# A change to a kernel

A Trainium2 kernel in raw Bass. Each change is traced through the code before it is run; then its result is given, and at the end why.

## The inputs

From the reference program:

~~~python
D_MODEL = 4096
BATCH = 1
SEQ = 512
DEPTH = 1
N_MEM = 256
D_MIX = D_MODEL
HEAD_DIM = 128
ATT_WIDTH = D_MIX // 2
ATT_HEADS = ATT_WIDTH // HEAD_DIM
ATT_KV_HEADS = 4
KV_WIDTH = ATT_KV_HEADS * HEAD_DIM
WINDOW = 128
BLOCK = 128
ROPE_THETA = 500000.0
ROT_DIM = HEAD_DIM // 4
LRU_WIDTH = D_MIX // 4
LRU_BLOCKS = 8
LRU_BLOCK_DIM = LRU_WIDTH // LRU_BLOCKS
CONV_WIDTH = 4
CONV_PAD = (2, 1)
LRU_C = 8.0
MEM_HEADS = 4
MEM_WIDTH = D_MIX // 4
MEM_HEAD_DIM = MEM_WIDTH // MEM_HEADS
EPS = 1e-6
SPLIT_WIDTHS = [ATT_WIDTH, KV_WIDTH, KV_WIDTH, LRU_WIDTH, MEM_WIDTH, ATT_WIDTH, LRU_WIDTH, MEM_WIDTH]
IN_WIDTH = sum(SPLIT_WIDTHS)
kernel_name = "hymba_bidir_swa_rglru_memxattn"
_drawn_inputs = setup_inputs
def setup_inputs(seed: int = 0) -> dict:
    key = jax.random.key(seed)
    ks = jax.random.split(key, 20)
    f32 = jnp.float32
    nrm = lambda k, shape, scale: jax.random.normal(k, shape, f32) * scale
    gain = lambda k, shape: 1.0 + 0.1 * jax.random.normal(k, shape, f32)
    u = jax.random.uniform(ks[11], (DEPTH, 2, LRU_WIDTH), f32, 0.9, 0.999)
    a0 = jnp.power(u, 1.0 / LRU_C)
    lam = jnp.log(a0) - jnp.log1p(-a0)
    return {
        "x": nrm(ks[0], (BATCH, SEQ, D_MODEL), 1.0),
        "mem": nrm(ks[1], (BATCH, N_MEM, D_MODEL), 1.0),
        "pre_norm_gain": gain(ks[2], (DEPTH, D_MODEL)),
        "w_in": nrm(ks[3], (DEPTH, D_MODEL, IN_WIDTH), D_MODEL ** -0.5),
        "att_sink": nrm(ks[4], (DEPTH, ATT_HEADS), 0.5),
        "conv_w": nrm(ks[5], (DEPTH, CONV_WIDTH, LRU_WIDTH), CONV_WIDTH ** -0.5),
        "conv_b": nrm(ks[6], (DEPTH, LRU_WIDTH), 0.02),
        "lru_w_a": nrm(ks[7], (DEPTH, 2, LRU_BLOCKS, LRU_BLOCK_DIM, LRU_BLOCK_DIM), LRU_BLOCK_DIM ** -0.5),
        "lru_b_a": nrm(ks[8], (DEPTH, 2, LRU_WIDTH), 0.02),
        "lru_w_x": nrm(ks[9], (DEPTH, 2, LRU_BLOCKS, LRU_BLOCK_DIM, LRU_BLOCK_DIM), LRU_BLOCK_DIM ** -0.5),
        "lru_b_x": nrm(ks[10], (DEPTH, 2, LRU_WIDTH), 0.02),
        "lru_lambda": lam,
        "mem_norm_gain": gain(ks[12], (DEPTH, D_MODEL)),
        "w_mem_kv": nrm(ks[13], (DEPTH, D_MODEL, 2 * MEM_WIDTH), D_MODEL ** -0.5),
        "att_out_gain": gain(ks[14], (DEPTH, ATT_WIDTH)),
        "lru_out_gain": gain(ks[15], (DEPTH, LRU_WIDTH)),
        "mem_out_gain": gain(ks[16], (DEPTH, MEM_WIDTH)),
        "w_out": nrm(ks[17], (DEPTH, D_MIX, D_MODEL), D_MIX ** -0.5),
        "post_norm_gain": gain(ks[18], (DEPTH, D_MODEL)),
    }
def setup_inputs(seed=0):
    import zlib
    import numpy as np
    out = dict(_drawn_inputs(seed))
    spreads = {}
    factors = {'att_sink': 8.0, 'lru_b_a': 38.373, 'lru_b_x': 23.35}
    for name, (base, spread) in spreads.items():
        noise = np.random.default_rng([zlib.crc32(name.encode()), seed]).standard_normal(out[name].shape)
        drawn = base * np.exp(spread * noise) if base else spread * noise
        out[name] = __import__('jax').numpy.asarray(drawn.astype(out[name].dtype))
    for name, factor in factors.items():
        out[name] = (out[name] * factor).astype(out[name].dtype)
    return out
~~~

## The kernel

This version passes the check below. Parts that the changes do not touch are left out, as marked.

~~~python
from contextlib import ExitStack, contextmanager
import numpy as np
import concourse.bass as bass
from concourse import mybir
F32 = mybir.dt.float32
F32R = mybir.dt.float32r
ALU = mybir.AluOpType
ACT = mybir.ActivationFunctionType
AX = mybir.AxisListType
P = 128
D_MODEL = 4096
SEQ = 512
N_MEM = 256
EPS = 1e-6
KT = D_MODEL // P
NT = 4
BW = NT * P
SB = SEQ // P
MB = N_MEM // P
HEADS = 16
# ... lines 21 to 23 left out
MEM_D = 256
MEM_SCALE = float(MEM_D) ** -0.5
# ... lines 26 to 29 left out
FIRST = 1
B_XLRU, B_K, B_V, B_Q, B_QMEM, B_Z, B_OUT, B_END = 4, 6, 7, 8, 12, 14, 22, 30
B_LRU, B_ATT, B_MEMATT = 6, 10, 14
RAW = 4
MEM_RAW = 8
B_MEM_END = 4
# ... lines 36 to 41 stand in the diff
PT_FIRST = (0, 1, 4, 7)
PT_AT = (0, 2, 5, 8)
G_MEM, G_PRE, G_OUT, N_GAINS = 0, 32, 64, 96
PAR = 88
C_CONVW, C_CONVB, C_BA, C_BX, C_LAM = 0, 32, 40, 56, 72
def hymba(nc, x, mem, pre_g, w_in, sink, conv_w, conv_b, w_a, b_a, w_x, b_x, lam, mem_g, w_mem,
          g_att, g_lru, g_mem, w_out, post_g, rope_cos, rope_sin, band_mask, identity, out):
    ctx = ExitStack()
    with ctx:
        def sem(name):
            return ctx.enter_context(nc.semaphore(name))
        used = {}
        def at(offset, name, shape, dt=F32):
            used[name] = offset + 32 * ((int(np.prod(shape[1:])) + 7) // 8)
            return nc.alloc_sbuf_tensor_at(name, shape, dt, offset=offset)
        class Region:
            def __init__(self, start, end):
                self.now, self.end = start, end
            def __call__(self, name, shape, dt=F32):
                t = at(self.now, name, shape, dt)
# ... lines 62 to 77 left out
        W = Region(LO + KT * SEQ * 4, top)
# ... lines 79 to 90 left out
        stage = W("stage", [P, NT, SEQ])
        sq_acc = W("sq_acc", [P, SEQ])
        sq_tmp = W("sq_tmp", [P, SEQ])
        at_side = W.now
        R = Region(at_side, top)
# ... lines 96 to 103 left out
        R.now = at_side + 20480
        m_rms = R("m_rms", [P, N_MEM])
        w_more = R("w_more", [P, MEM_RAW - RAW, BW])
        R = Region(at_side, top)
        r_bc = R("r_bc", [P, 3, SEQ])
        at_late = R.now
# ... lines 110 to 112 left out
        at_mixer = R.now
        R = Region(at_mixer, top)
# ... lines 115 to 124 left out
        R = Region(at_mixer, top)
        q_at, k_at, v_at = R.now, R.now + SEQ * 4, R.now + SEQ * 8
# ... lines 127 to 129 left out
        q_lo = at(q_at, "q_lo", [P, SEQ], F32R)
        k_lo = at(k_at, "k_lo", [P, SEQ], F32R)
        v_lo = at(v_at, "v_lo", [P, SEQ], F32R)
        R.now += 32
# ... lines 134 to 136 left out
        k_hi = R("k_hi", [P, SEQ], F32R)
        v_hi = R("v_hi", [P, SEQ], F32R)
        probs = R("probs", [P, 2, 3 * P])
        pt_hi = R("pt_hi", [P, 10, P], F32R)
# ... lines 141 to 158 stand in the diff
        g_hi = R("g_hi", [P, 2, SEQ], F32R)
        g_lo = R("g_lo", [P, 2, SEQ], F32R)
        o_buf = R("o_buf", [P, 2, SB, BW])
        post_row = R("post_row", [P, BW])
        o_ss = R("o_ss", [P, SB, 8])
        x_end = at(at_late, "x_end", [P, D_MODEL // 2])
        G = [ctx.enter_context(nc.psum_tensor(f"gemm{n}", [P, SEQ], F32)) for n in range(NT)]
        X = [ctx.enter_context(nc.psum_tensor(f"side{n}", [P, SEQ], F32)) for n in range(4)]
        def scratch(name, shape, dt=F32):
            return nc.dram_tensor(name, shape, dt, kind="Internal").ap()
        kvT = scratch("kvT", [4 * BW, N_MEM])
        projT = scratch("projT", [10 * BW, SEQ])
        yT = scratch("yT", [D_MODEL, SEQ])
# ... lines 172 to 178 left out
        proj_stored, y_stored, g_stored = sem("proj_stored"), sem("y_stored"), sem("g_stored")
# ... lines 180 to 193 left out
        scored, row_max, max_neg, sink_diff = (sem(n) for n in ("scored", "row_max", "max_neg", "sink_diff"))
# ... lines 195 to 197 left out
        y_out, y_sq, y_acc, y_free = sem("y_out"), sem("y_sq"), sem("y_acc"), sem("y_free")
        l_zero, l_xin, l_win, conv = (sem(n) for n in ("l_zero", "l_xin", "l_win", "conv"))
        l_mm, l_sig, l_exp, l_asq, l_ix = (sem(n) for n in ("l_mm", "l_sig", "l_exp", "l_asq", "l_ix"))
        l_neg, l_mult, l_b, l_scan, l_sum = (sem(n) for n in ("l_neg", "l_mult", "l_b", "l_scan", "l_sum"))
        mq_in, mk_in, mv_in = sem("mq_in"), sem("mk_in"), sem("mv_in")
        mq_hid, mq_lod, mk_hid, mk_lod = (sem(n) for n in ("mq_hid", "mq_lod", "mk_hid", "mk_lod"))
# ... lines 204 to 210 stand in the diff
        y_in = [sem(f"y_in{i}") for i in range(4)]
        acc_zero, post_in, o_sq, o_out = (sem(n) for n in ("acc_zero", "post_in", "o_sq", "o_out"))
        o_stored, o_free = sem("o_stored"), sem("o_free")
        passed = sem("passed")
# ... lines 215 to 217 left out
        def f32(ap):
            return ap.bitcast(F32)
# ... lines 220 to 223 left out
        def column(tile, i):
            return tile[:, i:i + 1] if isinstance(i, int) else tile[:, bass.ds(i, 1)]
        def m_lo_tile(k):
            return m_lo[:, k, :]
        def raw_slot(B, k, mem=False):
            if mem or (isinstance(B, int) and B < B_MEM_END):
# ... lines 230 to 240 left out
        def _(sp):
# ... lines 242 to 304 left out
            def lru_loads(B):
                def go(k):
                    for i, s in enumerate(TILE_AT):
                        if k == s:
                            t = (B - B_LRU) * 2 + i
                            sp.wait_ge(l_zero, 2)
                            sp.wait_ge(proj_stored, 64 * B - 64)
                            sp.wait_ge(conv, FIRST + 4 * t)
                            sp.dma_start(l_in[:, 2:2 + SEQ], projT[bass.ds(t * P, P), :]).then_inc(l_xin, 16)
# ... lines 314 to 323 left out
            def att_loads(B):
                def go(k):
                    g = B - B_ATT
                    if k == 0:
                        sp.wait_ge(proj_stored, 64 * B_Q)
# ... lines 329 to 331 left out
                        sp.wait_ge(scored, FIRST + 16 * g)
                        sp.dma_start(k_raw[:, :], projT[bass.ds(g * P + 2 * BW, P), :]).then_inc(k_in, 16)
                    for i, s in enumerate(HEAD_AT):
                        if k == (1 if i == 0 else HEAD_AT[i - 1] + 9):
                            if i == 0:
                                sp.wait_ge(proj_stored, 64 * B - 64)
                            sp.wait_ge(scored, FIRST + 16 * g + 4 * i)
                            sp.dma_start(q_raw[:, :], projT[bass.ds(g * BW + (4 * BW + i * P), P), :])\
                              .then_inc(q_in, 16)
                    if k == 3:
                        sp.wait_ge(pv_done, FIRST + 4 * g)
                        sp.dma_start(v_raw[:, :], projT[bass.ds(g * P + 3 * BW, P), :]).then_inc(v_in, 16)
                return go
            with sp.Fori(B_ATT, B_ATT + 2) as B:
                w_block(B, w_in, B - B_Q, att_loads(B))
            with sp.Fori(B_ATT + 2, B_MEMATT) as B:
                w_block(B, w_in, B - 4, att_loads(B))
            def mem_loads(k):
                for h, s in enumerate(MEMHEAD_AT):
# ... lines 351 to 368 stand in the diff
                def go(k):
                    n = k - 9
                    if 0 <= n < NT:
                        if n == 0:
                            sp.wait_ge(y_stored, 16 * 32)
                        sp.wait_ge(g_mul, FIRST + 4 * (B - 15) + n)
                        if not (isinstance(B, int) and B == 15):
                            sp.wait_ge(g_norm, FIRST + 4 * (B - 15))
                        sp.wait_ge(g_lod, FIRST + 4 * (B - 15))
                        sp.dma_start(g_y[:, n, :], yT[bass.ds((B - 15) * BW + n * P, P), :]).then_inc(gy_in[n], 16)
                return go
            with sp.Fori(B_Z + 1, B_OUT - 1) as B:
                w_block(B, w_in, B - 4, gate_loads(B))
            def y_load(t):
                sp.wait_ge(unit_done, 32 * (B_OUT - 1) + t + 1)
                sp.wait_ge(g_stored, 128 * (t // NT + 1))
# ... lines 385 to 409 left out
            def fin_load(j, loaded):
# ... lines 411 to 414 left out
                sp.dma_start(o_fin[:, :, j * BW:(j + 1) * BW],
                             o_rows[:, j * BW:(j + 1) * BW].rearrange("(b p) n -> p b n", p=P)).then_inc(loaded, 16)
# ... lines 417 to 433 left out
        def _(pe):
# ... lines 435 to 455 left out
            def after_gate(B):
                def wait(n):
                    pe.wait_ge(z_held, 4 * (B - 1 - B_Z) + n + 1)
# ... lines 459 to 526 left out
            def attention(B):
                g = B - B_ATT
                def scores(h, i):
# ... lines 530 to 538 left out
                    pe.matmul(s, q_lo[:, q], k_hi[:, kk], start=False, stop=True).then_inc(scored, 1)
                def turn(h, i):
                    pe.wait_ge(normed, 4 * h + i + 1)
                    if i < 2:
                        pe.wait_ge(pt_lod, FIRST + 4 * h)
                        pe.wait_ge(y_sq, FIRST + LRU_TILES + h)
# ... lines 545 to 563 left out
                def go(k):
                    if k == 1:
# ... lines 566 to 568 left out
                        pe.wait_ge(y_sq, FIRST + LRU_TILES + 4 * g)
# ... lines 570 to 600 left out
            def mem_attention(k):
                if k == 0:
                    pe.wait_ge(y_acc, FIRST + 24)
# ... lines 604 to 606 left out
                for h, s in enumerate(MEMHEAD_AT):
                    if k == s + 9:
                        mem_values(h)
                for h, s in enumerate(MEMHEAD_AT):
                    if k == s + 1:
                        pe.wait_ge(mv_in, 16 * h + 16)
                        if h:
                            pe.wait_ge(mp_lod, 2 * h)
                        else:
                            pe.wait_ge(r_sqrt, 2)
                        for b in range(MB):
                            for t in range(2):
                                tr = pe.transpose(X[2][:, (2 * b + t) * P:(2 * b + t + 1) * P],
                                                  mv_raw[:, t * N_MEM + b * P:t * N_MEM + (b + 1) * P], ident[:, :])
                        tr.then_inc(mv_trd, 1)
# ... lines 622 to 628 stand in the diff
                            for t in range(2):
                                kk = slice(t * N_MEM, (t + 1) * N_MEM)
                                pe.matmul(o, mq_hi[:, t, q], mk_hi[:, kk], start=(i % 2 == 0 and t == 0), stop=False,
                                          skip_group_check=True)
                                pe.matmul(o, mq_hi[:, t, q], mk_lo[:, kk], start=False, stop=False,
                                          skip_group_check=True)
                                mm = pe.matmul(o, mq_lo[:, t, q], mk_hi[:, kk], start=False,
                                               stop=(t == 1), skip_group_check=True)
                            if i % 2:
                                mm.then_inc(m_scored, 1)
                    if k == s + 7:
                        pe.wait_ge(m_norm, SB * h + SB)
                        pe.wait_ge(mv_lod, h + 1)
                        for b in range(MB):
# ... lines 643 to 645 left out
                            tr.then_inc(mp_trd, 1)
            def mem_values(h):
                pe.wait_ge(mp_lod, 2 * h + 2)
                pe.wait_ge(m_exp, SB * h + SB)
                for t in range(2):
                    for b in range(MB):
                        v = slice(b * MEM_D + t * P, b * MEM_D + (t + 1) * P)
                        pe.matmul(X[t][:, :], mv_hi[:, v], mpt_hi[:, b, :], start=(b == 0), stop=False)
                        pe.matmul(X[t][:, :], mv_hi[:, v], mpt_lo[:, b, :], start=False, stop=False)
                        mm = pe.matmul(X[t][:, :], mv_lo[:, v], mpt_hi[:, b, :], start=False, stop=(b == MB - 1))
# ... lines 656 to 664 stand in the diff
                gemm(B, u_hi, u_lo_tile, bank_free=after_gate(B))
            def y_ready(k):
                if k % 8 == 0:
                    pe.wait_ge(y_in[k // 8], 256)
# ... lines 669 to 694 left out
        def _(act):
            start_counts(act, l_sig, x_ev, y_sq)
            def split(B, k):
# ... lines 698 to 701 left out
                act.copy(w_hi[:, k % RING, :], raw).then_inc(hi_ready, 1)
# ... lines 703 to 706 left out
            def evac(B, width=SEQ):
                for n in (0, 2):
                    act.wait_ge(tile_done, 3 * B + n + 1)
                    act.copy(stage[:, n, 0:width], G[n][:, 0:width]).then_inc(act_evac, 1)
            def body(B, side=None, before=None, evacuate=evac):
                for j in range(LEAD, KT + LEAD):
                    b, k = (B, j) if j < KT else (B + 1, j - KT)
                    if before:
                        before(j)
                    if not (isinstance(B, int) and B == B_END - 1 and j >= KT):
                        split(b, k)
                    if side:
                        side(j - LEAD)
                evacuate(B)
            def proj_evac(B, width=SEQ):
                act.wait_ge(proj_stored, 64 * B)
# ... lines 723 to 728 left out
            act.copy(gains[:, :], X[2][:, 0:N_GAINS]).then_inc(par_ready, 1)
# ... lines 730 to 747 left out
            def second_side(t):
                if t < 8 and t % 2 == 0:
                    x_square(4 + t // 2)
                if t == 9:
                    act.wait_ge(par_tr, 2)
                    act.copy(par[:, :], X[3][:, 0:PAR]).then_inc(par_ready, 1)
# ... lines 754 to 769 left out
            body(3, x_out(3), before=lambda j: u_part(j - KT) if j >= KT else None,
                 evacuate=lambda B: proj_evac(B, N_MEM))
# ... lines 772 to 777 left out
            with act.Fori(B_LRU, B_ATT) as B:
                def lru(t):
                    for i, s in enumerate(TILE_AT):
# ... lines 781 to 788 left out
                        for d in range(2):
                            if t == s + 7 + d:
                                act.wait_ge(l_scan, FIRST + 2 * T)
                                act.wait_ge(y_sq, FIRST + T)
# ... lines 793 to 800 left out
                        if t == s + 15:
                            act.wait_ge(l_sum, T + 1)
                            act.wait_ge(y_acc, FIRST + T)
                            act.activation(sq_tmp[:, :], l_y[:, :], ACT.Square).then_inc(y_sq, 1)
                body(B, lru, evacuate=proj_evac)
            def attention(B):
                g = B - B_ATT
                def go(t):
                    if t == 0:
                        act.wait_ge(k_in, 16 * g + 16)
                        act.wait_ge(l_sum, LRU_TILES)
                        act.wait_ge(scored, FIRST + 16 * g)
                        act.copy(k_hi[:, :], k_raw[:, :]).then_inc(k_hid, 1)
                    if t == 2:
                        act.wait_ge(v_trd, FIRST + g + 1)
                        act.wait_ge(pv_done, FIRST + 4 * g)
                        act.copy(v_hi[:, :], X[2][:, :]).then_inc(v_hid, 1)
                    for i, s in enumerate(HEAD_AT):
                        h = 4 * g + i
                        if t == s + 8:
                            act.wait_ge(pv_done, FIRST + h + 1)
                            act.wait_ge(y_free, FIRST + LRU_TILES + h)
                            act.copy(y_sb[:, :], X[2][:, :]).then_inc(y_out, 1)
                            act.wait_ge(y_acc, FIRST + LRU_TILES + h)
                            act.activation(sq_tmp[:, :], X[2][:, :], ACT.Square).then_inc(y_sq, 1)
                    for i, s in enumerate(HEAD_AT):
                        h = 4 * g + i
                        if t == s:
                            act.wait_ge(q_in, 16 * h + 16)
                            act.wait_ge(scored, FIRST + 4 * h)
                            act.copy(q_hi[:, :], q_raw[:, :]).then_inc(q_hid, 1)
                        for pair in range(2):
                            if t == s + 1 + 3 * pair:
                                act.wait_ge(max_neg, 2 * h + pair + 1)
# ... lines 835 to 839 left out
                                act.wait_ge(sink_diff, 2 * h + pair + 1)
                                act.activation(srow[:, 16:18], srow[:, 12:14], ACT.Exp).then_inc(sink_exp, 1)
                            if t == s + 3 + 3 * pair:
                                for b in (2 * pair, 2 * pair + 1):
# ... lines 844 to 846 left out
                                    act.copy(pt_hi[:, PT_FIRST[b]:PT_FIRST[b] + 2 * nk - 1:2, :],
# ... lines 848 to 850 left out
            with act.Fori(B_ATT, B_MEMATT) as B:
                body(B, attention(B), evacuate=proj_evac)
            def rms(which, bank, width):
                act.wait_ge(r_sum, which + 1)
                act.activation(r_bc[:, which, :], X[bank][:, :], ACT.Sqrt, bias=eps[:, :],
                               scale=1.0 / width).then_inc(r_sqrt, 1)
            def sigmoids(B):
                for n in range(NT):
                    if n < NT - 1:
                        act.wait_ge(tile_done, 3 * B + n + 1)
                    else:
                        act.wait_ge(unit_done, 32 * B + 32)
# ... lines 863 to 869 stand in the diff
                if t == 0:
                    rms(0, 2, 2048.0)
                    rms(1, 3, 1024.0)
                for h, s in enumerate(MEMHEAD_AT):
# ... lines 874 to 884 stand in the diff
                        act.wait_ge(m_scored, 2 * h)
                        act.copy(mk_hi[:, :], mk_raw[:, :]).then_inc(mk_hid, 1)
                        act.wait_ge(mv_trd, h + 1)
                        act.wait_ge(m_pv, 2 * h)
                        act.copy(mv_hi[:, :], X[2][:, :]).then_inc(mv_hid, 1)
                    for d in range(2):
# ... lines 891 to 897 stand in the diff
                            act.wait_ge(mp_trd, 2 * h)
                            act.activation(mp[:, i, :], X[i // 2][:, (i % 2) * N_MEM:(i % 2 + 1) * N_MEM], ACT.Exp,
                                           bias=mrow[:, 4 + i:5 + i], scale=MEM_SCALE,
                                           accum_out=mrow[:, 8 + i:9 + i]).then_inc(m_exp, 1)
                    if t == s + 7:
                        for b in range(MB):
                            act.wait_ge(mp_trd, 2 * h + b + 1)
                            act.wait_ge(m_pv, 2 * h)
                            act.copy(mpt_hi[:, b, :], X[2 + b][:, :]).then_inc(mp_hid, 1)
            body(B_MEMATT, mem_attention, evacuate=sigmoids)
            def gates(B, late=None):
                def go(t):
                    if late:
                        late(t)
                    if t >= 6 and t % 2 == 0 and t < 6 + 2 * NT:
                        n = (t - 6) // 2
                        at_g = 4 * (B - 1 - B_Z) + n
                        act.wait_ge(g_mul, FIRST + at_g + 1)
                        if n >= 2:
                            act.wait_ge(g_stored, 128 * (B - 1 - B_Z) + 32 * (n - 1))
                        else:
# ... lines 919 to 925 stand in the diff
                o = B - B_OUT
                for n in range(SB):
                    act.wait_ge(o_out, 4 * o + n + 1)
                    act.wait_ge(g_mul, FIRST + 32)
                    if not (isinstance(B, int) and B == B_OUT):
                        act.wait_ge(o_sq, 4 * o)
                    act.activation(stage[:, n, :], G[n][:, :], ACT.Square,
                                   accum_out=column(o_ss[:, n, :], o)).then_inc(o_sq, 1)
            body(B_OUT, gates(B_OUT), evacuate=out_squares)
            with act.Fori(B_OUT + 1, B_END - 1) as B:
                body(B, evacuate=out_squares)
            body(B_END - 1, evacuate=out_squares)
# ... lines 938 to 941 left out
        def _(dve):
            start_counts(dve, conv, g_lod, g_mul, g_norm, k_lod, l_neg, l_scan, pt_lod,
                         q_lod, row_max)
            def split(B, k):
                dve.wait_ge(hi_ready, 32 * B + k + 1)
                dve.tensor_tensor(w_lo[:, k % RING, :], raw_slot(B, k)[0], f32(w_hi[:, k % RING, :]),
                                  ALU.subtract).then_inc(lo_ready, 1)
# ... lines 949 to 952 left out
            def evac(B, width=SEQ):
                for n in (1, 3):
# ... lines 955 to 958 left out
                    dve.tensor_copy(stage[:, n, 0:width], G[n][:, 0:width]).then_inc(dve_evac, 1)
            def body(B, side=None, before=None, evacuate=evac):
                for j in range(LEAD, KT + LEAD):
                    b, k = (B, j) if j < KT else (B + 1, j - KT)
                    if before:
                        before(j)
                    if not (isinstance(B, int) and B == B_END - 1 and j >= KT):
                        split(b, k)
                    if side:
                        side(j - LEAD)
                evacuate(B)
            def proj_evac(B, width=SEQ):
                dve.wait_ge(proj_stored, 64 * B)
# ... lines 972 to 974 left out
            def m_part(t):
                dve.wait_ge(m_hid, t + 1)
                dve.scalar_tensor_tensor(m_lo[:, t, :], X[t % 4][:, 0:N_MEM], gains[:, G_MEM + t:G_MEM + t + 1],
                                         f32(m_hi[:, t, :]), ALU.mult, ALU.subtract).then_inc(m_lod, 1)
# ... lines 979 to 981 left out
            def mem_stats(t):
# ... lines 983 to 988 left out
                if t == 29:
# ... lines 990 to 993 left out
                    dve.tensor_tensor(m_mv[:, :, 0], m_mv[:, :, 0], m_mv[:, :, 0], ALU.mult).then_inc(m_stat, 1)
# ... lines 995 to 1005 left out
            body(0, mem_stats, lambda j: m_part(j) if j < KT else None, lambda B: proj_evac(B, N_MEM))
            def x_stats(t):
                if t == 3:
                    dve.wait_ge(m_spread, 1)
                    dve.tensor_copy(m_rms[:, :], X[0][:, 0:N_MEM]).then_inc(m_rms_set, 1)
                if t == 30:
# ... lines 1012 to 1014 left out
                    dve.tensor_scalar(x_rstd[:, :], x_rstd[:, :], 1.0 / D_MODEL, EPS, ALU.mult, ALU.add)\
# ... lines 1016 to 1019 left out
            body(1, x_stats, evacuate=lambda B: proj_evac(B, N_MEM))
            body(2, evacuate=lambda B: proj_evac(B, N_MEM))
            body(3, before=lambda j: u_part(j - KT) if j >= KT else None,
                 evacuate=lambda B: proj_evac(B, N_MEM))
# ... lines 1024 to 1031 stand in the diff
                    dve.stream_shuffle(rot[:, :], stage[0:ROT, n, :], halves).then_inc(swapped, 1)
            cd = [0]
            def step(ins):
                cd[0] += 1
                ins.then_inc(cd_dve, 1)
                dve.wait_ge(cd_dve, cd[0])
            def decay(t):
                lam_c = par[:, C_LAM:C_LAM + 16]
                e, z, z2, s = tiny[:, 0:16], tiny[:, 16:32], tiny[:, 32:48], cdec[:, :]
                if t == 10:
                    dve.wait_ge(par_ready, 2)
                    step(dve.tensor_scalar(s, lam_c, -1.0, None, ALU.mult))
                    step(dve.tensor_tensor(e, lam_c, s, ALU.max))
                if t == 16:
# ... lines 1046 to 1048 left out
                    step(dve.tensor_tensor(z, z, e, ALU.mult))
                    step(dve.tensor_tensor(z2, z, z, ALU.mult))
# ... lines 1051 to 1061 left out
            def lru(B, rope=None):
                def go(t):
                    if rope is not None:
                        rope_swap(B, rope, t)
                    for i, s in enumerate(TILE_AT):
                        T = 2 * (B - B_LRU) + i
                        for d in range(2):
                            if t == s + 12 + d:
                                dve.wait_ge(l_b, FIRST + 2 * T + d + 1)
                                o, a, v = l_h[:, d, :], l_a[:, d, :], l_n[:, d, :]
                                if d == 0:
                                    dve.tensor_tensor_scan(o, a, v, 0.0, ALU.mult, ALU.add).then_inc(l_scan, 1)
# ... lines 1074 to 1076 left out
                        if t == s + 14:
                            dve.wait_ge(l_scan, FIRST + 2 * T + 2)
                            dve.wait_ge(y_free, FIRST + T)
                            dve.wait_ge(y_sq, FIRST + T)
                            dve.tensor_tensor(l_y[:, :], l_h[:, 0, :], l_h[:, 1, :], ALU.add).then_inc(l_sum, 1)
                        if t == s:
# ... lines 1083 to 1085 left out
                            dve.tensor_scalar(xc[:, :], l_in[:, 0:SEQ], par[:, bass.ds(T + C_CONVW, 1)],
                                              par[:, bass.ds(T + C_CONVB, 1)], ALU.mult, ALU.add).then_inc(conv, 1)
                        for j in range(1, 4):
                            if t == s + j:
                                dve.wait_ge(conv, FIRST + 4 * T + j)
                                dve.scalar_tensor_tensor(xc[:, :], l_in[:, j:j + SEQ],
                                                         par[:, bass.ds(T + (C_CONVW + 8 * j), 1)], xc[:, :],
                                                         ALU.mult, ALU.add).then_inc(conv, 1)
                        if t == s + 9:
                            for d in range(2):
                                dve.wait_ge(l_asq, 2 * T + d + 1)
                                dve.wait_ge(l_exp, 4 * T + 2 * d + 2)
                                dve.scalar_tensor_tensor(l_n[:, d, :], l_n[:, d, :], 1.0, l_t[:, d, :], ALU.add,
                                                         ALU.mult).then_inc(l_neg, 1)
# ... lines 1100 to 1103 left out
            def attention(B, rope):
                g = B - B_ATT
                def go(t):
                    if rope:
                        rope_swap(B, g + 2, t)
                    if t == 0:
                        dve.wait_ge(k_hid, g + 1)
                        dve.tensor_tensor(k_lo[:, :], k_raw[:, :], f32(k_hi[:, :]), ALU.subtract).then_inc(k_lod, 1)
                        dve.wait_ge(const_in, 32)
                        dve.tensor_copy(sink4[:, :], sinks[:, bass.ds(4 * g, 4)]).then_inc(sink_set, 1)
                    if t == 2:
                        dve.wait_ge(v_hid, g + 1)
                        dve.tensor_tensor(v_lo[:, :], X[2][:, :], f32(v_hi[:, :]), ALU.subtract).then_inc(v_lod, 1)
                    for i, s in enumerate(HEAD_AT):
# ... lines 1118 to 1122 left out
                        for pair in range(2):
                            if t == s + 3 + 3 * pair:
                                for b in (2 * pair, 2 * pair + 1):
# ... lines 1126 to 1128 left out
                                    dve.tensor_tensor(pt_lo[:, slots, :],
                                                      X[2 + b % 2][:, 0:nk * P].rearrange("p (j q) -> p j q", q=P),
                                                      f32(pt_hi[:, slots, :]), ALU.subtract).then_inc(pt_lod, 1)
                            if t == s + 1 + 3 * pair - pair:
                                sk = sink4[:, i:i + 1]
                                dve.wait_ge(sink_set, g + 1)
                                for e in range(2):
# ... lines 1136 to 1138 left out
                                    dve.wait_ge(scored, FIRST + 4 * h + b + 1)
# ... lines 1140 to 1147 left out
                                dve.wait_ge(row_max, FIRST + 4 * h + 2 * pair + 2)
                                dve.tensor_scalar(srow[:, 4:6], srow[:, 0:2], -1.0, None, ALU.mult)\
                                   .then_inc(max_neg, 1)
                                dve.wait_ge(max_neg, 2 * h + pair + 1)
                                dve.tensor_scalar(srow[:, 12:14], srow[:, 4:6], sk, None, ALU.add)\
                                   .then_inc(sink_diff, 1)
                            if t == s + 2 + 3 * pair:
                                dve.wait_ge(exped, 4 * h + 2 * pair + 2)
                                dve.wait_ge(sink_exp, 2 * h + pair + 1)
                                dve.tensor_tensor(srow[:, 18:20], srow[:, 8:10], srow[:, 16:18], ALU.add)\
                                   .then_inc(denom, 1)
                                dve.wait_ge(denom, 2 * h + pair + 1)
                                dve.reciprocal(srow[:, 20:22], srow[:, 18:20]).then_inc(recip, 1)
                                dve.wait_ge(recip, 2 * h + pair + 1)
# ... lines 1162 to 1169 left out
            def hold(B):
                for n in range(NT):
                    dve.wait_ge(sig_done, 4 * (B - B_Z) + n + 1)
                    dve.tensor_tensor(stage[:, n, :], stage[:, n, :], G[n][:, :], ALU.mult).then_inc(z_held, 1)
            def rms(which):
                dve.wait_ge(r_sqrt, which + 1)
                dve.reciprocal(r_bc[:, which, :], r_bc[:, which, :]).then_inc(r_ready, 1)
            def mem_attention(t):
                if t == 0:
                    rms(0)
                    rms(1)
                for h, s in enumerate(MEMHEAD_AT):
                    if t == s + 1:
                        dve.wait_ge(mk_hid, h + 1)
                        dve.tensor_tensor(mk_lo[:, :], mk_raw[:, :], f32(mk_hi[:, :]), ALU.subtract)\
                           .then_inc(mk_lod, 1)
                        dve.wait_ge(mv_hid, h + 1)
                        dve.tensor_tensor(mv_lo[:, :], X[2][:, :], f32(mv_hi[:, :]), ALU.subtract)\
                           .then_inc(mv_lod, 1)
# ... lines 1189 to 1195 stand in the diff
                            dve.wait_ge(m_scored, 2 * h + i + 1)
                            dve.reduce_max(mrow[:, 2 * i:2 * i + 2],
                                           X[i][:, :].rearrange("p (b m) -> p b m", b=2), AX.X).then_inc(m_max, 1)
                            dve.wait_ge(m_max, 2 * h + i + 1)
                            dve.tensor_scalar(mrow[:, 4 + 2 * i:6 + 2 * i], mrow[:, 2 * i:2 * i + 2], -MEM_SCALE,
                                              None, ALU.mult).then_inc(m_neg, 1)
                    if t == s + 6:
# ... lines 1203 to 1205 left out
                        for i in range(SB):
                            dve.tensor_scalar(mp[:, i, :], mp[:, i, :], mrow[:, 12 + i:13 + i], None, ALU.mult)\
                               .then_inc(m_norm, 1)
                    if t == s + 7:
                        dve.wait_ge(y_stored, 16 * 24)
                        for b in range(MB):
                            dve.wait_ge(mp_hid, 2 * h + b + 1)
                            dve.tensor_tensor(mpt_lo[:, b, :], X[2 + b][:, :], f32(mpt_hi[:, b, :]), ALU.subtract)\
                               .then_inc(mp_lod, 1)
            body(B_MEMATT, mem_attention, evacuate=hold)
            def gates(B, which, late=None):
                def go(t):
                    if late:
                        late(t)
                    if t >= 5 and t < 5 + 2 * NT:
                        n = (t - 5) // 2
                        at_g = 4 * (B - 1 - B_Z) + n
                        if t % 2 == 1:
                            dve.wait_ge(gy_in[n], 16 * (B - B_Z))
                            dve.wait_ge(r_ready, which + 1)
                            dve.scalar_tensor_tensor(g_y[:, n, :], g_y[:, n, :],
                                                     gains[:, bass.ds(at_g + G_OUT, 1)] if not isinstance(B, int)
                                                     else gains[:, at_g + G_OUT:at_g + G_OUT + 1],
                                                     r_bc[:, which, :], ALU.mult, ALU.mult).then_inc(g_norm, 1)
                            dve.wait_ge(g_norm, FIRST + at_g + 1)
                            dve.wait_ge(z_held, at_g + 1)
                            dve.tensor_tensor(g_y[:, n, :], g_y[:, n, :], stage[:, n, :], ALU.mult)\
                               .then_inc(g_mul, 1)
                        else:
                            dve.wait_ge(g_hid, at_g + 1)
# ... lines 1236 to 1242 stand in the diff
                body(B, gates(B, 1), evacuate=hold)
            body(B_OUT - 1, gates(B_OUT - 1, 2), evacuate=hold)
            def out_rows(B, buffer=None):
                def go(_):
                    o = B - B_OUT
                    for n in range(SB):
# ... lines 1249 to 1252 left out
                        if n == 0:
                            dve.wait_ge(post_in, 16 * o + 16)
                            if buffer is not None and not (isinstance(B, int) and B == B_OUT):
                                dve.wait_ge(o_free, o)
                        dst = o_fin[:, n, 7 * BW:8 * BW] if buffer is None else o_buf[:, buffer, n, :]
                        dve.tensor_tensor(dst, G[n][:, :], post_row[:, :], ALU.mult).then_inc(o_out, 1)
                return go
            body(B_OUT, gates(B_OUT, 2), evacuate=out_rows(B_OUT, 0))
            with dve.Fori(0, 3) as pair:
# ... lines 1262 to 1272 left out
            for h in range(2):
                for c in range(SB):
# ... lines 1275 to 1278 left out
                    dve.scalar_tensor_tensor(o_fin[:, c, cols], o_fin[:, c, cols], tiny[:, 16 + c:17 + c],
                                             x_part, ALU.mult, ALU.add).then_inc(f_done, 1)
        @block.gpsimd
        def _(pool):
            start_counts(pool, l_b, l_ix, y_acc, y_free, o_free, rope_done)
# ... lines 1284 to 1293 stand in the diff
                        pool.tensor_tensor(v, v, m_rms[:, :], ALU.mult).then_inc(kv_scaled, 1)
                        pool.wait_ge(kv_scaled, 4 * B + n + 1)
                    if rope is not None:
                        r = 4 * rope + n
                        pool.wait_ge(swapped, r + 1)
                        pool.tensor_tensor(rot[:, :], rot[:, :], rope_s[:, :], ALU.mult).then_inc(rope_mul, 1)
                        v = stage[0:ROT, n, :]
                        pool.tensor_tensor(v, v, rope_c[:, :], ALU.mult).then_inc(rope_mul, 1)
                        pool.wait_ge(rope_mul, 2 * r + 2)
                        pool.tensor_tensor(v, v, rot[:, :], ALU.add).then_inc(rope_done, 1)
                        pool.wait_ge(rope_done, FIRST + r + 1)
                    pool.dma_start(dst(n), stage[:, n, 0:width]).then_inc(proj_stored, 16)
            def kv_rows(B):
                return lambda n: kvT[bass.ds(B * BW + n * P, P), :]
            def proj_rows(B):
                return lambda n: projT[bass.ds((B - 4) * BW + n * P, P), :]
            pool.wait_ge(m_rms_set, 1)
            store(0, kv_rows(0), N_MEM)
# ... lines 1312 to 1330 left out
            def lru_tile(T):
                for d in range(2):
                    pool.wait_ge(l_sig, FIRST + 4 * T + d + 3)
                    pool.wait_ge(conv, FIRST + 4 * T + 4)
                    pool.tensor_tensor(l_i[:, d, :], l_i[:, d, :], xc[:, :], ALU.mult).then_inc(l_ix, 1)
                for d in range(2):
                    pool.wait_ge(l_exp, 4 * T + 2 * d + 1)
                    pool.wait_ge(l_scan, FIRST + 2 * T)
                    pool.tensor_tensor(l_n[:, d, :], l_a[:, d, :], l_a[:, d, :], ALU.mult).then_inc(l_asq, 1)
                for d in range(2):
                    pool.wait_ge(l_mult, 2 * T + d + 1)
                    pool.wait_ge(l_ix, FIRST + 2 * T + d + 1)
                    pool.tensor_tensor(l_n[:, d, :], l_n[:, d, :], l_i[:, d, :], ALU.mult).then_inc(l_b, 1)
                pool.wait_ge(l_sum, T + 1)
                pool.dma_start(yT[bass.ds(T * P + 16 * P, P), :], l_y[:, :]).then_inc(y_stored, 16)
                pool.wait_ge(y_sq, FIRST + T + 1)
                pool.wait_ge(y_acc, FIRST + T)
                pool.tensor_tensor(r_bc[:, 1, :], r_bc[:, 1, :], sq_tmp[:, :], ALU.add).then_inc(y_acc, 1)
                pool.wait_ge(y_stored, 16 * T + 16)
                pool.sem_inc(y_free, 1)
            with pool.Fori(0, 2) as pair:
# ... lines 1352 to 1359 stand in the diff
                pool.dma_start(yT[bass.ds(h * P, P), :], y_sb[:, :]).then_inc(y_stored, 16)
                pool.wait_ge(y_sq, FIRST + LRU_TILES + h + 1)
                pool.wait_ge(y_acc, FIRST + LRU_TILES + h)
                pool.tensor_tensor(sq_acc[:, :], sq_acc[:, :], sq_tmp[:, :], ALU.add).then_inc(y_acc, 1)
# ... lines 1364 to 1381 stand in the diff
                    for part, made, dst in ((g_hi, g_hid, gT_hi), (g_lo, g_lod, gT_lo)):
                        pool.wait_ge(made, (FIRST if made is g_lod else 0) + 4 * z + n + 1)
                        pool.sem_inc(passed, 1)
                        pool.dma_start(dst[bass.ds(z * BW + n * P, P), :], f32(part[:, n % 2, :]))\
                            .then_inc(g_stored, 16)
                    pool.wait_ge(g_stored, 128 * z + 32 * n + 32)
            def out_store(o, buffer):
                pool.wait_ge(o_out, 4 * o + 4)
                pool.sem_inc(passed, 1)
                pool.dma_start(o_rows[:, bass.ds(o * BW, BW)].rearrange("(b p) n -> p b n", p=P),
# ... lines 1392 to 1394 left out
            with pool.Fori(0, 3) as pair:
                out_store(2 * pair, 0)
                out_store(2 * pair + 1, 1)
# ... lines 1398 to 1426 left out
~~~

## The check

Each version is built for the chip and then run in the instruction-level simulator with its race detector on. The run must end, and the outputs must be finite and agree with the reference within bounds. A version can fail by a data race, a semaphore race, a deadlock, NaN or inf, wrong values, a read of memory that it has not written, or a refusal by the build. The simulator fills memory that was never written with NaN and refuses most reads of bytes that still belong to an earlier tile.

## Change 1, to the kernel above

~~~diff
--- before.py
+++ after.py
@@ -36,6 +36,7 @@
 RING = 4
 LEAD = 3
 HEAD_AT = (1, 8, 15, 22)
+SWAP_AT = (1, 4, 12, 18)
 TILE_AT = (0, 16)
 MEMHEAD_AT = (1, 8, 15, 22)
 BAND = [(max(i - 1, 0), min(i + 1, SB - 1) - max(i - 1, 0) + 1) for i in range(SB)]
@@ -141,18 +142,20 @@
         pt_lo = R("pt_lo", [P, 10, P], F32R)
         y_sb = R("y_sb", [P, SEQ])
         R = Region(at_late, top)
-        mq_raw = R("mq_raw", [P, SEQ])
+        mq_raw = R("mq_raw", [P, 2, SEQ])
         mk_raw = R("mk_raw", [P, 2 * N_MEM])
+        mq_lo = at(at_late, "mq_lo", [P, 2, SEQ], F32R)
+        mk_lo = at(at_late + 2 * SEQ * 4, "mk_lo", [P, 2 * N_MEM], F32R)
+        assert R.now == at_mixer
         mv_raw = R("mv_raw", [P, 2 * N_MEM])
         mrow = R("mrow", [P, 16])
         mq_hi = R("mq_hi", [P, 2, SEQ], F32R)
-        mq_lo = R("mq_lo", [P, 2, SEQ], F32R)
         mk_hi = R("mk_hi", [P, 2 * N_MEM], F32R)
-        mk_lo = R("mk_lo", [P, 2 * N_MEM], F32R)
         mv_hi = R("mv_hi", [P, MB * MEM_D], F32R)
         mv_lo = R("mv_lo", [P, MB * MEM_D], F32R)
         mp = R("mp", [P, SB, N_MEM])
         mpt_hi = R("mpt_hi", [P, MB, SEQ], F32R)
+        m_y = R("m_y", [P, 2, SEQ])
         mpt_lo = R("mpt_lo", [P, MB, SEQ], F32R)
         R = Region(at_late, top)
         g_y = R("g_y", [P, NT, SEQ])
@@ -204,7 +207,7 @@
         mv_trd, mv_hid, mv_lod = sem("mv_trd"), sem("mv_hid"), sem("mv_lod")
         m_scored, m_max, m_neg, m_exp, m_rec, m_norm = (
             sem(n) for n in ("m_scored", "m_max", "m_neg", "m_exp", "m_rec", "m_norm"))
-        mp_trd, mp_hid, mp_lod, m_pv = (sem(n) for n in ("mp_trd", "mp_hid", "mp_lod", "m_pv"))
+        mp_trd, mp_hid, mp_lod, m_pv, my_sq = (sem(n) for n in ("mp_trd", "mp_hid", "mp_lod", "m_pv", "my_sq"))
         r_sum, r_sqrt, r_ready = sem("r_sum"), sem("r_sqrt"), sem("r_ready")
         gy_in = [sem(f"gy_in{n}") for n in range(NT)]
         g_norm, g_mul, g_hid, g_lod = (sem(n) for n in ("g_norm", "g_mul", "g_hid", "g_lod"))
@@ -351,18 +354,23 @@
                     at0 = s + 4
                     if k == at0:
                         sp.wait_ge(proj_stored, 64 * (13 + min(h, 1)))
-                        sp.wait_ge(mk_lod, h)
+                        if h:
+                            sp.wait_ge(m_scored, 2 * h)
+                        else:
+                            sp.wait_ge(scored, FIRST + 4 * HEADS)
                         sp.dma_start(mk_raw[:, :].rearrange("p (t m) -> p t m", t=2),
                                      kvT[h * MEM_D:(h + 1) * MEM_D, :].rearrange("(t p) m -> p t m", p=P))\
                           .then_inc(mk_in, 16)
-                        sp.wait_ge(mv_trd, h)
+                        if h:
+                            sp.wait_ge(mv_trd, h)
                         sp.dma_start(mv_raw[:, :].rearrange("p (t m) -> p t m", t=2),
                                      kvT[2 * BW + h * MEM_D:2 * BW + (h + 1) * MEM_D, :]
                                      .rearrange("(t p) m -> p t m", p=P)).then_inc(mv_in, 16)
                     for t in range(2):
                         if k == at0 + 2 * t + (1 if t else 0):
-                            sp.wait_ge(mq_lod, 2 * h + t)
-                            sp.dma_start(mq_raw[:, :], projT[8 * BW + (2 * h + t) * P:8 * BW + (2 * h + t + 1) * P, :])\
+                            if h:
+                                sp.wait_ge(m_scored, 2 * h)
+                            sp.dma_start(mq_raw[:, t, :], projT[8 * BW + (2 * h + t) * P:8 * BW + (2 * h + t + 1) * P, :])\
                               .then_inc(mq_in, 16)
             w_block(B_MEMATT, w_in, 10, mem_loads)
             def gate_loads(B):
@@ -622,7 +630,7 @@
                     if k == s + 4:
                         pe.wait_ge(mk_lod, h + 1)
                         pe.wait_ge(mq_lod, 2 * h + 2)
-                        pe.wait_ge(y_sq, FIRST + 24 + 2 * h)
+                        pe.wait_ge(y_out, HEADS + 2 * h)
                         for i in range(SB):
                             o = X[i // 2][:, (i % 2) * N_MEM:(i % 2 + 1) * N_MEM]
                             q = slice(i * P, (i + 1) * P)
@@ -656,9 +664,8 @@
                     mm.then_inc(m_pv, 1)
             gemm(B_MEMATT, u_hi, u_lo_tile, at_unit=mem_attention)
             def mem_norm(k):
-                if k == 2:
+                if k == 8:
                     pe.wait_ge(y_acc, FIRST + 32)
-                    pe.wait_ge(y_sq, FIRST + 32)
                     out_norm(2, r_bc[:, 2, :], 2)
             gemm(B_Z + 1, u_hi, u_lo_tile, bank_free=after_gate(B_Z + 1), at_unit=mem_norm)
             with pe.Fori(B_Z + 2, B_OUT) as B:
@@ -863,7 +870,6 @@
                     if n == 0:
                         if isinstance(B, int) and B == B_Z:
                             act.wait_ge(proj_stored, 64 * 14)
-                            act.wait_ge(y_stored, 16 * 32)
                         act.wait_ge(g_mul, FIRST + 4 * (B - B_Z))
                     act.activation(stage[:, n, :], G[n][:, :], ACT.Sigmoid).then_inc(sig_done, 1)
             def mem_attention(t):
@@ -874,11 +880,10 @@
                     if t == s + 9:
                         for d in range(2):
                             act.wait_ge(m_pv, 2 * h + d + 1)
-                            act.wait_ge(proj_stored, 64 * 14)
-                            act.wait_ge(y_stored, 16 * (24 + 2 * h + d))
-                            act.copy(stage[:, 2, :], X[d][:, :]).then_inc(y_out, 1)
-                            act.wait_ge(y_acc, FIRST + 24 + 2 * h + d)
-                            act.activation(sq_tmp[:, :], X[d][:, :], ACT.Square).then_inc(y_sq, 1)
+                            if h:
+                                act.wait_ge(y_stored, 16 * (23 + 2 * h + d))
+                                act.wait_ge(y_acc, FIRST + 23 + 2 * h + d)
+                            act.copy(m_y[:, d, :], X[d][:, :]).then_inc(y_out, 1)
                 for h, s in enumerate(MEMHEAD_AT):
                     if t == s + 1:
                         act.wait_ge(mk_in, 16 * h + 16)
@@ -891,7 +896,7 @@
                         if t == s + 1 + 2 * d:
                             act.wait_ge(mq_in, 16 * (2 * h + d) + 16)
                             act.wait_ge(m_scored, 2 * h)
-                            act.copy(mq_hi[:, d, :], mq_raw[:, :]).then_inc(mq_hid, 1)
+                            act.copy(mq_hi[:, d, :], mq_raw[:, d, :]).then_inc(mq_hid, 1)
                     if t == s + 5:
                         for i in range(SB):
                             act.wait_ge(m_neg, 2 * h + i // 2 + 1)
@@ -919,7 +924,7 @@
                             act.wait_ge(g_stored, 128 * (B - 1 - B_Z))
                         act.copy(g_hi[:, n % 2, :], g_y[:, n, :]).then_inc(g_hid, 1)
                 return go
-            body(B_Z + 1, gates(B_Z + 1, lambda t: rms(2, 2, 1024.0) if t == 2 else None), evacuate=sigmoids)
+            body(B_Z + 1, gates(B_Z + 1, lambda t: rms(2, 2, 1024.0) if t == 8 else None), evacuate=sigmoids)
             with act.Fori(B_Z + 2, B_OUT) as B:
                 body(B, gates(B), evacuate=sigmoids)
             def out_squares(B):
@@ -1024,8 +1029,9 @@
             body(B_XLRU, before=lambda j: u_part(j) if j < KT else None, evacuate=proj_evac)
             halves = [(i + ROT // 2) % ROT for i in range(ROT)]
             def rope_swap(B, r, t):
-                n = t - 1
-                if 0 <= n < NT:
+                for n in range(NT):
+                    if t != SWAP_AT[n]:
+                        continue
                     dve.wait_ge(act_evac if n % 2 == 0 else dve_evac, 2 * (B - 1) + n // 2 + 1)
                     dve.wait_ge(rope_done, FIRST + 4 * r + n)
                     dve.sem_inc(passed, 1)
@@ -1189,7 +1195,7 @@
                     for d in range(2):
                         if t == s + 1 + 2 * d:
                             dve.wait_ge(mq_hid, 2 * h + d + 1)
-                            dve.tensor_tensor(mq_lo[:, d, :], mq_raw[:, :], f32(mq_hi[:, d, :]), ALU.subtract)\
+                            dve.tensor_tensor(mq_lo[:, d, :], mq_raw[:, d, :], f32(mq_hi[:, d, :]), ALU.subtract)\
                                .then_inc(mq_lod, 1)
                     if t == s + 4:
                         for i in range(2):
@@ -1236,7 +1242,7 @@
                             dve.tensor_tensor(g_lo[:, n % 2, :], g_y[:, n, :], f32(g_hi[:, n % 2, :]),
                                               ALU.subtract).then_inc(g_lod, 1)
                 return go
-            body(B_Z + 1, gates(B_Z + 1, 0, lambda t: rms(2) if t == 2 else None), evacuate=hold)
+            body(B_Z + 1, gates(B_Z + 1, 0, lambda t: rms(2) if t == 8 else None), evacuate=hold)
             with dve.Fori(B_Z + 2, B_Z + 5) as B:
                 body(B, gates(B, 0), evacuate=hold)
             with dve.Fori(B_Z + 5, B_Z + 7) as B:
@@ -1284,10 +1290,10 @@
             pool.memset(sq_acc[:, :], 0.0).then_inc(acc_zero, 1)
             def copied(B, n):
                 pool.wait_ge(dve_evac if n % 2 else act_evac, 2 * B + n // 2 + 1)
-            def store(B, dst, width=SEQ, rope=None):
-                if not (isinstance(B, int) and B == 0):
+            def store(B, dst, width=SEQ, rope=None, tiles=range(NT)):
+                if 0 in tiles and not (isinstance(B, int) and B == 0):
                     pool.wait_ge(proj_stored, 64 * B)
-                for n in range(NT):
+                for n in tiles:
                     copied(B, n)
                     if width == N_MEM:
                         v = stage[:, n, 0:width]
@@ -1352,8 +1358,9 @@
                 store(2 * pair + (B_LRU - 1), proj_rows(2 * pair + (B_LRU - 1)))
                 lru_tile(4 * pair)
                 lru_tile(4 * pair + 1)
-                store(2 * pair + B_LRU, proj_rows(2 * pair + B_LRU), rope=pair)
+                store(2 * pair + B_LRU, proj_rows(2 * pair + B_LRU), rope=pair, tiles=(0, 1))
                 lru_tile(4 * pair + 2)
+                store(2 * pair + B_LRU, proj_rows(2 * pair + B_LRU), rope=pair, tiles=(2, 3))
                 lru_tile(4 * pair + 3)
             def head_out(h):
                 pool.wait_ge(y_out, h + 1)
@@ -1364,18 +1371,20 @@
                 pool.wait_ge(y_stored, 16 * (LRU_TILES + 1) + 16 * h)
                 pool.sem_inc(y_free, 1)
             with pool.Fori(B_ATT, B_MEMATT - 1) as B:
-                store(B - 1, proj_rows(B - 1), rope=B - B_ATT + 2)
-                for i in range(4):
+                for i, tiles in enumerate(((0, 1), (2,), (3,), ())):
+                    store(B - 1, proj_rows(B - 1), rope=B - B_ATT + 2, tiles=tiles)
                     head_out(4 * (B - B_ATT) + i)
             store(B_MEMATT - 2, proj_rows(B_MEMATT - 2))
             for i in range(4):
                 head_out(12 + i)
             store(B_MEMATT - 1, proj_rows(B_MEMATT - 1))
             for i in range(8):
-                pool.wait_ge(y_out, 16 + i + 1)
-                pool.dma_start(yT[(24 + i) * P:(25 + i) * P, :], stage[:, 2, :]).then_inc(y_stored, 16)
-                pool.wait_ge(y_sq, FIRST + 24 + i + 1)
+                pool.wait_ge(y_out, HEADS + i + 1)
+                v = m_y[:, i % 2, :]
+                pool.dma_start(yT[(24 + i) * P:(25 + i) * P, :], v).then_inc(y_stored, 16)
                 pool.wait_ge(y_acc, FIRST + 24 + i)
+                pool.tensor_tensor(sq_tmp[:, :], v, v, ALU.mult).then_inc(my_sq, 1)
+                pool.wait_ge(my_sq, i + 1)
                 pool.tensor_tensor(r_bc[:, 2, :], r_bc[:, 2, :], sq_tmp[:, :], ALU.add).then_inc(y_acc, 1)
             with pool.Fori(0, 8) as z:
                 for n in range(NT):
~~~

### Trace

1. The hunks in order.
- `SWAP_AT = (1, 4, 12, 18)` is added.
- `mq_raw` becomes [P,2,SEQ]. `mq_lo` and `mk_lo` are laid over `mq_raw` and `mk_raw`. `mv_raw` moves to `at_mixer`. `m_y` [P,2,SEQ] is new.
- Semaphore `my_sq` is added.
- SP `mem_loads` waits on `scored` and `m_scored`.
- PE scores wait on `y_out` instead of `y_sq`. `mem_norm` moves to k = 8 and drops its `y_sq` wait.
- ACT `sigmoids` drops a `y_stored` wait.
- ACT copies the memory output to `m_y[:, d, :]` with new waits. The square is removed, and the `mq_hi` source gains index d.
- `rms(2)` moves to t = 8 on ACT and DVE.
- `rope_swap` follows `SWAP_AT`. DVE `mq_lo` reads `mq_raw[:, d, :]`.
- Pool `store` takes `tiles`, and its calls are interleaved with `lru_tile` and `head_out`.
- The pool memory loop stores from `m_y` and squares there.

2. Space. The old tiles at `at_late` were 2048 + 2048 + 2048 bytes; now `mq_raw` 4096 + `mk_raw` 2048 = 6144. The assert needs `at_mixer` at `at_late` + 6144; lines 110 to 112 are left out. From `at_mixer` the new offsets are:
- `mv_raw` 0, `mrow` 2048, `mq_hi` 2112, `mk_hi` 6208
- `mv_hi` 8256, `mv_lo` 10304, `mp` 12352, `mpt_hi` 16448
- `m_y` 20544, `mpt_lo` 24640, end 28736

If the assert holds, the old list (64 + 4096 + 4096 + 2048·4 + 4096·3) also ends at 28736. No growth.

3. Does laying `mq_lo` over `mq_raw` lose data? DVE computes raw minus hi element for element at the same address, after `mq_hid` says ACT has copied raw. `mk_lo` follows `mk_hid`. The overlap is exact, so each element is read before it is replaced. Refill for h = 1 waits `sp.wait_ge(m_scored, 2 * h)` = 2, after head 0's matmuls have read `mq_lo` and `mk_lo`. Closed.

4. Does head 0's load hit live attention data? `mv_raw` lies over `q_lo` (at `q_at`). SP has already waited `scored, FIRST + 4 * HEADS` = 65, and the score matmul reading `q_lo` carries that increment. `mq_hi` at 2112 to 6208 crosses `k_lo` and `v_lo`. ACT writes it after its own `pv_done` wait for head 15 (s + 8 = 30 in block 13), so values are finished. The bytes at `at_late` are re-laid from 6144 bytes of the left-out lines; the SP wait `proj_stored` 64·13 stands in both versions.

5. Can the stronger SP waits deadlock? At k = 5 of block 14 SP waits for scores of block 13, whose weight tiles it issued earlier. At k = 12 it waits `m_scored` 2, which PE produces at k = 5; that needs mq parts loaded at k = 5 and 8. No cycle.

6. PE overwrites X[0] and X[1] at k = s + 4 after `y_out, HEADS + 2 * h`. For h = 1 that is 18: both copies of head 0 are complete, and the copy is now the only reader. For h = 0, 16 follows head 15's `pv_done`, hence its exponentials and row maxima. Closed.

7. Rope order. In the LRU pair, swaps at t = 1 and 4 feed tiles (0, 1). Pool then runs `lru_tile(4 * pair + 2)`, which needs `l_sum` at t = 14. Of Pool, swap 2 at t = 12 needs only tile 1's `rope_done`. Swap 3 at t = 18 needs tile 2, after that `lru_tile`. The next tile's `l_asq` is needed at t = 25. In attention, `y_out` comes at t = 9, 16, 23, 30, so tile 2 (swap at 12) and tile 3 (swap at 18) fit between. `0 in tiles` keeps one store wait per block, and `()` stores nothing. Closed.

8. Pool memory loop. `sq_tmp` is written by pool after `y_acc, FIRST + 24 + i`, so the previous add has read it. `my_sq` orders square before add. All operands are SBUF, so GpSimd may use them. `m_y` is filled by ACT before `y_out`.

9. Refill of `m_y`. ACT for h ≥ 1 runs `act.wait_ge(y_stored, 16 * (23 + 2 * h + d))`. Eight LRU stores and sixteen head stores make 24·16 = 384. Store i = 0 brings 400, i = 1 brings 416. For h = 1, d = 0 the wait is 400, meant as "store 0 has left `m_y[:, 0, :]`". Arithmetically the right constant.

10. Can store 1's increments meet that 400? Pool issues store 0, waits `y_acc` 25, squares, waits `my_sq` 1, adds, then for i = 1 waits `y_out` 18 and issues store 1. Nothing in that path waits on `y_stored`. ACT gives `y_out` 17 and 18 at head 0 with no store wait because of `if h:`. So both DMAs can be in flight when ACT reaches head 1's wait. The Trainium skill's DMA page says each transfer adds its 16 in pieces from independent engines, and warns that two transfers in flight on one semaphore can pass a threshold meant for the first.

11. Does another wait order it? ACT's next wait `y_acc, FIRST + 25` shows only that pool's add of i = 0 is finished, not its DMA. DVE's `y_stored, 16 * 24` covers the heads alone. SP's `y_stored, 16 * 32` is later. The heads and LRU tiles differ: pool waits `y_stored` after each store, e.g. `16 * T + 16`. The old memory path had one buffer, and ACT waited `16 * (24 + 2 * h + d)` before each copy, so one store was in flight at a time. With two, 400 can be reached by 8 + 8. ACT may then overwrite `m_y[:, 0, :]` under store 0's read. This stays open.

12. For h = 1, d = 1 the wait is 416; stores 0 and 1 are by then the only ones surely issued, though store 2 may already be issued after d = 0's copy, so the same mix recurs. Heads 2 and 3 repeat it.

13. Remaining places. In `sigmoids`, `stage` no longer carries memory output, and `proj_stored` 64·14 covers its readers. `rms(2)` at 8 has PE, ACT and DVE all at 8; `y_acc` FIRST + 32 needs only pool and block 14's copies. SP's gate load at k = 9 waits for the whole total of `y_stored`, 512, which no mixture can fake. Closed.

14. Weighing. Layout, banks, counts and progress hold where printed. The unclosed fault is ACT's intermediate `y_stored` threshold with two unordered stores incrementing the same semaphore. The resulting overwrite of `m_y` is its consequence, but the ambiguous wait is met first. The forecast is a semaphore race.

Verdict before the run: it fails with a semaphore race (chance of passing: 12 in 100).

### Result

The version failed with a semaphore race.

~~~text
SemaphoreRace: SP (I-2021) increments semaphore 199:mq_in from 16 to 32 and is not ordered after Activation (I-11165)'s wait for it >= 16, which can be met by SP (I-2014) (incremented it to 16) and also by this update: on hardware the wait may pass after either.
~~~

## Trying a fix

SP loads head 0's query halves into `mq_raw[:, 0, :]` at k = 5 and `mq_raw[:, 1, :]` at k = 8, both raising `mq_in`. ACT waits for `mq_in` >= 16 to copy half 0. SP's removed wait on `mq_lod` (`2 * h + t`) held load 1 behind that copy; now `if h:` leaves head 0 without a wait, and `m_scored` 2h never separates two halves. Load 1, raising 16 to 32, may supply part of ACT's 16. A repair must order each increment after the counted ones; waiting for load 0's arrival does so and leaves the separate buffers. Step 10 traced the same slip on `y_stored`: pool store 1 may help meet ACT's 400. A pool wait before each store mends it. Both reuse existing semaphores.

~~~diff
--- before.py
+++ after.py
@@ -371,4 +371,6 @@
                             if h:
                                 sp.wait_ge(m_scored, 2 * h)
+                            if t:
+                                sp.wait_ge(mq_in, 32 * h + 16)
                             sp.dma_start(mq_raw[:, t, :], projT[8 * BW + (2 * h + t) * P:8 * BW + (2 * h + t + 1) * P, :])\
                               .then_inc(mq_in, 16)
@@ -1381,4 +1383,5 @@
             for i in range(8):
                 pool.wait_ge(y_out, HEADS + i + 1)
+                pool.wait_ge(y_stored, 16 * (24 + i))
                 v = m_y[:, i % 2, :]
                 pool.dma_start(yT[(24 + i) * P:(25 + i) * P, :], v).then_inc(y_stored, 16)
~~~

Load 1 of head h is issued only after `mq_in` reaches 32h + 16, and store i only after `y_stored` reaches 384 + 16i, so each increment follows those an earlier wait counted. Both new waits need only transfers already issued, so neither adds a cycle, and space is unchanged. The remaining risk lies in the re-laid tiles, the moved rope stores and the left-out lines, where a second fault could have been hidden. Chance of passing: 80 in 100.

The patched version passed the check.

The run confirms that the check passes with both waits in; no run tested the pool hunk alone, and the patched version was not run on a chip. The patch cures the `mq_in` race and keeps both halves of `mq_raw` and of `m_y`. The try's "A repair must order each increment after the counted ones" is too strict: ordering the increment after the wait itself, as the old `mq_lod` wait did, would also do. It gives up the overlap of the two half loads, and of the memory stores with each other. A semaphore for each half, on each side, would keep both overlaps.

## Why change 1 failed

The rule that decides the case: an increment that a wait did not count is safe if it is ordered after that wait, or after the increments that the wait counted. Before the change the first held, because `mq_lod` ≥ 1 comes from DVE after `mq_hid`, and so after ACT's wait. The patch supplies the second.

A chip could be harmed too: the Trainium skill's DMA page says that two DMAs in flight on one semaphore can satisfy the first's threshold with the second's engine completions.

The trace in hindsight. The forecast reached the outcome by a wrong cause: it named `y_stored`, and the check reported `mq_in`. Steps 10 and 11 decided it. Steps 3 and 5 handled the query loads, but asked only about refill and progress, and step 14 then took the `y_stored` threshold for the one unclosed fault. Step 11's "covers the heads alone" is inexact: `16 * 24` counts the eight LRU stores and the sixteen head stores, as step 9 says; it still covers no memory store. By the same rule the `y_stored` doubt is likely a real second fault, but no run showed it: the patched version orders each memory store after the one before it. Step 2's `at_mixer` assert, and the bytes at `at_late` in step 4, rest on left-out lines; the build and the passing run bear them out.

To carry over. When a change splits a buffer and loosens the wait before each of several DMAs on one semaphore, check that each later DMA is still ordered after the consumer's wait on the earlier one, or after the earlier one's arrival, for every such semaphore and not just the first found.
